# A change to a kernel

A Trainium2 kernel in Tile. Each change is traced through the code before it is run; then its result is given, and at the end why.

## The reference

~~~python
import math
import jax, jax.numpy as jnp
from jax import lax
import numpy as np
D_MODEL = 1024
BATCH = 1
SEQ = 1024
DEPTH = 2
N_MIXERS = 2
N_META = 16
POOL_WINDOWS = (2, 4, 8, 16)
N_POOL_GROUPS = len(POOL_WINDOWS)
POOL_GC = D_MODEL // N_POOL_GROUPS
HEAD_DIM = 64
N_HEADS = D_MODEL // (2 * HEAD_DIM)
V_DIM = 2 * HEAD_DIM
Q_BLOCK = 128
N_BUCKETS = 32
MAX_DISTANCE = 128
D_FF = ((8 * D_MODEL + 3 * 256 - 1) // (3 * 256)) * 256
N_POOL_LAYERS = (DEPTH + 1) // 2
N_ATTN_LAYERS = DEPTH // 2
RMS_EPS = 1e-6
NEG_INF = -1e30
kernel_name = "hybrid_pool_diffattn_swiglu"
def rms_norm(x, g):
    xf = x.astype(jnp.float32)
    y = xf * lax.rsqrt(jnp.mean(xf * xf, axis=-1, keepdims=True) + RMS_EPS)
    return (y * g.astype(jnp.float32)).astype(x.dtype)
def pool_mixer(h, w_groups, scale):
    B, L, D = h.shape
    hf = h.astype(jnp.float32)
    c0 = jnp.concatenate([jnp.zeros((B, 1, D), jnp.float32), jnp.cumsum(hf, axis=1)], axis=1)
    t = jnp.arange(L)
    outs = []
    for g, w in enumerate(POOL_WINDOWS):
        sl = slice(g * POOL_GC, (g + 1) * POOL_GC)
        cg = c0[:, :, sl]
        lead = jnp.concatenate([jnp.zeros((B, w - 1, POOL_GC), jnp.float32), cg[:, : L + 1 - w]], axis=1)
        cnt = jnp.minimum(t + 1, w).astype(jnp.float32)[None, :, None]
        pooled = (cg[:, 1:] - lead) / cnt - hf[:, :, sl]
        outs.append(pooled.astype(h.dtype) @ w_groups[g])
    return jnp.concatenate(outs, axis=-1) * scale
def t5_causal_bucket(rel):
    n = jnp.maximum(rel, 0)
    max_exact = N_BUCKETS // 2
    nf = jnp.maximum(n, max_exact).astype(jnp.float32)
    large = max_exact + (jnp.log(nf / max_exact) / math.log(MAX_DISTANCE / max_exact)
                         * (N_BUCKETS - max_exact)).astype(jnp.int32)
    large = jnp.minimum(large, N_BUCKETS - 1)
    return jnp.where(n < max_exact, n, large)
def diff_attention(h, w_qkv, w_o, lq1, lk1, lq2, lk2, subln_g, rel_bias, lambda_init):
    B, L, D = h.shape
    Lp = ((L + Q_BLOCK - 1) // Q_BLOCK) * Q_BLOCK
    pad = ((0, 0), (0, Lp - L), (0, 0))
    qkv = h @ w_qkv
    q, k, v = jnp.split(qkv, 3, axis=-1)
    q = jnp.pad(q, pad).reshape(B, Lp, N_HEADS, 2, HEAD_DIM).transpose(0, 2, 3, 1, 4)
    k = jnp.pad(k, pad).reshape(B, Lp, N_HEADS, 2, HEAD_DIM).transpose(0, 2, 3, 1, 4)
    v = jnp.pad(v, pad).reshape(B, Lp, N_HEADS, V_DIM).transpose(0, 2, 1, 3).astype(jnp.float32)
    lam = (jnp.exp(jnp.sum(lq1.astype(jnp.float32) * lk1.astype(jnp.float32)))
           - jnp.exp(jnp.sum(lq2.astype(jnp.float32) * lk2.astype(jnp.float32))) + lambda_init)
    scale = 1.0 / math.sqrt(HEAD_DIM)
    kpos = jnp.arange(Lp)
    def block(i):
        q0 = i * Q_BLOCK
        qb = lax.dynamic_slice_in_dim(q, q0, Q_BLOCK, axis=3)
        rel = (q0 + jnp.arange(Q_BLOCK))[:, None] - kpos[None, :]
        bias = rel_bias[t5_causal_bucket(rel)].astype(jnp.float32).transpose(2, 0, 1)
        s = jnp.einsum('bhmqd,bhmkd->bhmqk', qb, k).astype(jnp.float32) * scale + bias[None, :, None]
        s = jnp.where(rel >= 0, s, NEG_INF)
        p = jax.nn.softmax(s, axis=-1)
        a = p[:, :, 0] - lam * p[:, :, 1]
        return jnp.einsum('bhqk,bhkv->bhqv', a, v)
    o = lax.map(block, jnp.arange(Lp // Q_BLOCK))
    o = o.transpose(1, 0, 3, 2, 4).reshape(B, Lp, N_HEADS, V_DIM)[:, :L]
    o = rms_norm(o, subln_g) * (1.0 - lambda_init)
    return o.reshape(B, L, D).astype(h.dtype) @ w_o
def swiglu(h, w_gate, w_up, w_down):
    return (jax.nn.silu(h @ w_gate) * (h @ w_up)) @ w_down
def setup_inputs(seed: int = 0) -> dict:
    key = jax.random.key(seed)
    ks = jax.random.split(key, 20)
    f32 = jnp.float32
    nrm = lambda k, s, sc: jax.random.normal(k, s, f32) * sc
    D, F = D_MODEL, D_FF
    return {
        "x": nrm(ks[0], (BATCH, SEQ, D), 1.0),
        "meta_tokens": nrm(ks[1], (N_META, D), 1.0),
        "rel_bias": nrm(ks[2], (N_BUCKETS, N_HEADS), 0.5),
        "mix_norm_g": 1.0 + nrm(ks[3], (DEPTH, D), 0.05),
        "ffn_norm_g": 1.0 + nrm(ks[4], (DEPTH, D), 0.05),
        "pool_w": nrm(ks[5], (N_POOL_LAYERS, N_POOL_GROUPS, POOL_GC, POOL_GC), POOL_GC ** -0.5),
        "pool_scale": 1.0 + nrm(ks[6], (N_POOL_LAYERS, D), 0.1),
        "attn_w_qkv": nrm(ks[7], (N_ATTN_LAYERS, D, 3 * D), D ** -0.5),
        "attn_w_o": nrm(ks[8], (N_ATTN_LAYERS, D, D), D ** -0.5),
        "lambda_q1": nrm(ks[9], (N_ATTN_LAYERS, HEAD_DIM), 0.1),
        "lambda_k1": nrm(ks[10], (N_ATTN_LAYERS, HEAD_DIM), 0.1),
        "lambda_q2": nrm(ks[11], (N_ATTN_LAYERS, HEAD_DIM), 0.1),
        "lambda_k2": nrm(ks[12], (N_ATTN_LAYERS, HEAD_DIM), 0.1),
        "subln_g": 1.0 + nrm(ks[13], (N_ATTN_LAYERS, V_DIM), 0.05),
        "ffn_w_gate": nrm(ks[14], (DEPTH, D, F), D ** -0.5),
        "ffn_w_up": nrm(ks[15], (DEPTH, D, F), D ** -0.5),
        "ffn_w_down": nrm(ks[16], (DEPTH, F, D), F ** -0.5),
        "final_norm_g": 1.0 + nrm(ks[17], (D,), 0.05),
    }
def reference(x, meta_tokens, rel_bias, mix_norm_g, ffn_norm_g, pool_w, pool_scale,
              attn_w_qkv, attn_w_o, lambda_q1, lambda_k1, lambda_q2, lambda_k2, subln_g,
              ffn_w_gate, ffn_w_up, ffn_w_down, final_norm_g):
    B = x.shape[0]
    meta = jnp.broadcast_to(meta_tokens.astype(x.dtype)[None], (B, N_META, D_MODEL))
    h = jnp.concatenate([meta, x], axis=1)
    for i in range(DEPTH):
        hn = rms_norm(h, mix_norm_g[i])
        j = i // N_MIXERS
        if i % N_MIXERS == 0:
            h = h + pool_mixer(hn, pool_w[j], pool_scale[j])
        else:
            lambda_init = 0.8 - 0.6 * math.exp(-0.3 * i)
            h = h + diff_attention(hn, attn_w_qkv[j], attn_w_o[j], lambda_q1[j], lambda_k1[j],
                                   lambda_q2[j], lambda_k2[j], subln_g[j], rel_bias, lambda_init)
        h = h + swiglu(rms_norm(h, ffn_norm_g[i]), ffn_w_gate[i], ffn_w_up[i], ffn_w_down[i])
    h = rms_norm(h, final_norm_g)
    return h[:, N_META:]
_drawn_inputs = setup_inputs
def setup_inputs(seed=0):
    import zlib
    import numpy as np
    out = dict(_drawn_inputs(seed))
    spreads = {}
    factors = {}
    for name, (base, spread) in spreads.items():
        noise = np.random.default_rng([zlib.crc32(name.encode()), seed]).standard_normal(out[name].shape)
        drawn = base * np.exp(spread * noise) if base else spread * noise
        out[name] = __import__('jax').numpy.asarray(drawn.astype(out[name].dtype))
    for name, factor in factors.items():
        out[name] = (out[name] * factor).astype(out[name].dtype)
    return out
~~~

## The kernel

This version passes the check below. Parts that the changes do not touch are left out, as marked.

~~~python
import math
from contextlib import ExitStack
import numpy as np
import concourse.bass as bass
import concourse.tile as tile
from concourse import mybir
F32 = mybir.dt.float32
F32R = mybir.dt.float32r
AF = mybir.ActivationFunctionType
ALU = mybir.AluOpType
AX = mybir.AxisListType
P = 128
D = 1024
KT = D // P
N_META = 16
SEQ = 1024
L = SEQ + N_META
F = 2816
FT = F // P
NH = 8
HD = 64
WC = (348, 348, 344)
C0 = (0, 348, 696)
NCH = 3
WMAX = 348
HALO = 16
KB = 116
NKB = 9
NBUCK = 32
# ... lines 30 to 33 left out
BW = 240
NU = BW + P - 1
VCOLS = {"mix0": 0, "ffn0": 8, "mix1": 16, "ffn1": 24, "fin": 32, "pscale": 40, "subg": 48}
def kblocks(n):
    return [(b, min(KB, L - b * KB)) for b in range(-(-n // KB))]
class Trunk:
    def __init__(self, ctx, tc, ap):
        self.ctx, self.tc, self.nc, self.ap = ctx, tc, tc.nc, ap
        nc = self.nc
        self.const = ctx.enter_context(tc.tile_pool(name="const", bufs=1))
        self.xnp = ctx.enter_context(tc.tile_pool(name="xnp", bufs=6))
        self.wp = ctx.enter_context(tc.tile_pool(name="wp", bufs=4))
        self.psA = ctx.enter_context(tc.tile_pool(name="psA", bufs=2, space=bass.MemoryType.PSUM))
        self.psB = ctx.enter_context(tc.tile_pool(name="psB", bufs=4, space=bass.MemoryType.PSUM))
        c = self.const
        self.ident = c.tile([P, P], F32, name="ident")
        self.ones = c.tile([P, P], F32, name="ones")
        self.vec = c.tile([P, 49], F32, name="vec")
        self.eps = c.tile([P, 1], F32, name="eps")
# ... lines 53 to 59 stand in the diff
        return self.vec[:, o : o + 1]
    def psb(self, nm):
# ... lines 62 to 75 stand in the diff
        wh, wl = w
        xh, xl = x
# ... lines 78 to 233 stand in the diff
        self.vdram = tc.dram_tile((NH, NU + 1), F32, name="vdram")
        self.lam = c.tile([P, 1], F32, name="lam")
        self.subg = c.tile([P, 1], F32, name="subg")
        with tc.tile_pool(name="su", bufs=1) as su:
            rb = su.tile([NBUCK + 1, NH], F32, name="rb")
            oh = su.tile([NBUCK + 1, NU + 1], F32, name="oh")
# ... lines 240 to 242 left out
            ps = self.psb("ps_bias")
# ... lines 244 to 247 left out
            lv = su.tile([P, 4, HD], F32, name="lv")
            for i in range(4):
                nc.sync.dma_start(lv[:, i, :], ap["lam"][i : i + 1, :].to_broadcast([P, HD]))
            pr = su.tile([P, 2, HD], F32, name="pr")
            nc.vector.tensor_tensor(pr[:, 0, :], lv[:, 0, :], lv[:, 1, :], op=ALU.mult)
            nc.vector.tensor_tensor(pr[:, 1, :], lv[:, 2, :], lv[:, 3, :], op=ALU.mult)
            sm = su.tile([P, 2], F32, name="sm")
            nc.vector.tensor_reduce(sm, pr, op=ALU.add, axis=AX.X)
            ex = su.tile([P, 2], F32, name="ex")
            nc.scalar.activation(ex, sm, AF.Exp)
# ... lines 258 to 264 stand in the diff
        ps = self.psb(f"bflip_{h}")
        self.nc.tensor.matmul(ps[:, :BW], self.flip, raw, start=True, stop=True)
        t = self.ap_pool.tile([P, BW], F32, tag="bias", name=f"bias_{h}")
        self.nc.scalar.copy(t, ps[:, :BW])
        return t
    def attn_prep(self, h):
        s = {"w": {}}
        s["bias"] = self.load_bias(h)
        pl = self.ap_pool
        s["qh"] = pl.tile([P, L], F32R, tag="qh", name=f"qh_{h}")
# ... lines 275 to 281 stand in the diff
        nc, ap = self.nc, self.ap
        wi, c = divmod(step, NCH)
        if c == 0:
            s["w"][wi] = self.load_w(ap["wqkv"][wi * NH + h], self.wp, f"w{wi}_{h}", "w")
        wt = s["w"][wi]
        a = N_META if (wi == 0 and c == 0) else 0
        b = WC[c]
        xh, xl = xn[c]
        ps = self.psb(f"pj_{h}_{wi}_{c}")
        for k in range(KT):
            ww = [t[:, k * P : k * P + P] for t in wt]
            self.mm3(ps[:, : b - a], ww, (xh[:, k, a:b], xl[:, k, a:b]), k == 0, k == KT - 1)
        o, w = C0[c] + a, b - a
        if wi == 0:
            qh, ql = s["qh"][:, o : o + w], s["ql"][:, o : o + w]
            nc.scalar.activation(qh, ps[:, :w], AF.Copy, scale=HD ** -0.5)
            nc.vector.scalar_tensor_tensor(ql, ps[:, :w], HD ** -0.5, qh.bitcast(F32), op0=ALU.mult, op1=ALU.subtract)
        elif wi == 1:
            kh, kl = s["kh"][:, o : o + w], s["kl"][:, o : o + w]
# ... lines 301 to 311 stand in the diff
                vh = s["vhl"][:rows, 3 * c + i0 : 3 * c + i1, 0:P]
                vl = s["vhl"][:rows, 3 * c + i0 : 3 * c + i1, P : 2 * P]
                nc.scalar.copy(vh, pt[:rows, i0:i1, :])
                nc.vector.tensor_tensor(vl, pt[:rows, i0:i1, :], vh.bitcast(F32), op=ALU.subtract)
    def scores(self, h, s, i):
        nc = self.nc
        pl = self.ap_pool
# ... lines 319 to 321 left out
        k0 = n - nk
        nseg = 1 if nk <= 512 else 2
        w = nk // nseg
        if nseg == 1:
            t = self.psa(f"s_{h}_{i}")
            main = [t[:, m : m + 1, :w] for m in range(2)]
        else:
            main = [self.psa(f"s{m}_{h}_{i}")[:, :, :w] for m in range(2)]
        ovf = [self.psb(f"so{m}_{h}")[:, :N_META] for m in range(2)] if k0 else None
        def score(outs, ka, kb):
            for pi, (qq, kk) in enumerate((("qh", "kh"), ("qh", "kl"), ("ql", "kh"))):
                for m in range(2):
                    r = slice(HD * m, HD * m + HD)
                    nc.tensor.matmul(outs[m], s[qq][r, q0 : q0 + P], s[kk][r, ka:kb], start=pi == 0, stop=pi == 2)
        for g in range(nseg):
            score([main[m][:, g, :] for m in range(2)], k0 + g * w, k0 + (g + 1) * w)
        if k0:
            score(ovf, 0, N_META)
        bw = min(BW, n)
        bias = s["bias"][:, BW - bw :]
# ... lines 342 to 352 stand in the diff
                nc.vector.tensor_tensor(nm2[:, 1:2], nm2[:, 0:1], nm, op=ALU.min)
# ... lines 354 to 376 stand in the diff
        ah = self.ap_pool.tile([KB, NKB, P], F32R, tag="ath", name=f"ath_{h}_{i}")
        al = self.ap_pool.tile([KB, NKB, P], F32R, tag="atl", name=f"atl_{h}_{i}")
        for b0 in range(0, len(bl), 4):
            grp = bl[b0 : b0 + 4]
            pt = self.psb(f"at_{h}_{i}_{b0}").rearrange("p (b n) -> p b n", n=P)
            for j, (kb, rows) in enumerate(grp):
                nc.tensor.transpose(pt[:rows, j, :], a[:, kb * KB : kb * KB + rows], self.ident)
            rows = grp[0][1]
            assert all(r == rows for _, r in grp)
# ... lines 386 to 391 stand in the diff
            last = j == len(bl) - 1
            def full(stop):
                nc.tensor.matmul(po[:, : 2 * P], ah[:rows, kb, :], v, start=j == 0, stop=stop)
            def part():
                nc.tensor.matmul(po[:, :P], al[:rows, kb, :], v[:, :P], start=False, stop=False)
            if last:
                part()
                full(True)
            else:
                full(False)
                part()
        nc.scalar.copy(o8[:, i, :], po[:, P : 2 * P])
        nc.vector.tensor_tensor(o8[:, i, :], po[:, :P], o8[:, i, :], op=ALU.add)
        sq = self.sp.tile([P, P], F32, tag="osq", bufs=1, name=f"osq_{h}_{i}")
        nc.scalar.activation(sq, o8[:, i, :], AF.Square, accum_out=ssq[:, i : i + 1])
    def finish_head(self, h, o8, ssq):
        nc = self.nc
        st = self.sp.tile([P, 8], F32, tag="ost", name=f"ost_{h}")
        nc.scalar.activation(st, ssq, AF.Sqrt, bias=self.eps, scale=1.0 / (2 * HD))
# ... lines 411 to 468 stand in the diff
            for m in range(KT):
# ... lines 470 to 476 stand in the diff
    def run(self):
# ... lines 478 to 518 stand in the diff
    large = max_exact + (np.log(nf / np.float32(max_exact)) / np.float32(math.log(MAXDIST / max_exact)) * np.float32(NBUCK - max_exact)).astype(np.int32)
    large = np.minimum(large, NBUCK - 1)
    return np.where(n < max_exact, n, large)
def constants():
    onehot = np.zeros((NBUCK + 1, NU + 1), np.float32)
    delta = (NU - 1 - np.arange(NU)) - (P - 1)
    for x, d in enumerate(delta):
# ... lines 526 to 531 left out
    cnt = np.ones((P, 4, HALO), np.float32)
# ... lines 533 to 543 left out
def kernel(**inputs):
# ... lines 545 to 547 left out
    con = np.ascontiguousarray
# ... lines 549 to 554 left out
    vecs = np.concatenate(
        [gv(v["mix_norm_g"][0]), gv(v["ffn_norm_g"][0]), gv(v["mix_norm_g"][1]), gv(v["ffn_norm_g"][1]),
         gv(v["final_norm_g"]), gv(v["pool_scale"][0]), v["subln_g"][0].reshape(P, 1)], axis=1)
    pw = v["pool_w"][0].reshape(2, 2, 2, P, 2 * P).transpose(0, 3, 1, 2, 4).reshape(2, P, D)
    qkv = v["attn_w_qkv"][0]
    arrs = {
        "x": con(xt),
        "vecs": con(vecs),
        "pw": con(pw),
        "gate": con(np.concatenate([cols(v["ffn_w_gate"][l], FT) for l in range(2)])),
        "up": con(np.concatenate([cols(v["ffn_w_up"][l], FT) for l in range(2)])),
# ... lines 566 to 571 stand in the diff
    arrs.update(constants())
    nc = _bacc.Bacc("TRN2", target_bir_lowering=False, num_devices=1, dynamic_dma_scratch_size=1024)
    arrays, ap = {}, {}
    for name, a in arrs.items():
        arrays[f"in_{name}_dram"] = a
        ap[name] = nc.dram_tensor(f"in_{name}_dram", a.shape, mybir.dt.from_np(a.dtype), kind="ExternalInput").ap()
    ap["out"] = nc.dram_tensor("out_0_dram", (D, SEQ), F32, kind="ExternalOutput").ap()
# ... lines 579 to 582 left out
~~~

## The check

Each version is built for the chip and then run in the instruction-level simulator with its race detector on. The run must end, and the outputs must be finite and agree with the reference within bounds. A version can fail by a data race, a semaphore race, a deadlock, NaN or inf, wrong values, a read of memory that it has not written, or a refusal by the build. The simulator fills memory that was never written with NaN and refuses most reads of bytes that still belong to an earlier tile. Tile gives a tile its slot at its first write; tiles of one tag take their slots in the order in which the code first writes them, while other ready work may be reordered; a deadlock over slots is found when the kernel is built. The race detector takes semaphore waits and drains, with what follows from them, as order. Queue order serves between TensorE's matmuls and transposes, except in the row-tile case below; on another engine it does not order a compute instruction's write after an earlier compute instruction's read, whatever the distance. It also counts as data races, when nothing orders them, two engines on one PSUM bank and 32-partition quadrant, reads included; two matmuls from different row tiles of one tiling mode into one bank and quadrant; and two Pool instructions in which different Q7 cores both read or both write the same 16 partitions, the cores being counted from each operand's start partition. A wait on an engine's compute instruction covers its earlier compute instructions. Most reads of SBUF or PSUM bytes last written under another tensor's name are refused, padding included.

## Change 1, to the kernel above

~~~diff
--- before.py
+++ after.py
@@ -53,7 +53,6 @@
         self.flip = c.tile([P, P], F32, name="flip")
         nc.vector.memset(self.ones, 1.0)
         nc.vector.memset(self.eps, EPS)
-        nc.sync.dma_start(self.vec, ap["vecs"])
         self.hs = None
     def gcol(self, nm, k):
         o = VCOLS[nm] + k
@@ -62,14 +61,15 @@
         return self.psB.tile([P, 512], F32, tag="b", name=nm)
     def psa(self, nm):
         return self.psA.tile([P, 2, 512], F32, tag="a", name=nm)
-    def load_w(self, src, pool, nm, tag):
-        nc = self.nc
-        raw = self.wp.tile([P, D], F32, tag="raw", bufs=3, name=f"raw_{nm}")
+    def load_w(self, src, pool, nm, tag, eng=None):
+        nc = self.nc
+        eng = eng or nc.vector
+        raw = self.wp.tile([P, D], F32, tag="raw", bufs=2, name=f"raw_{nm}")
         nc.sync.dma_start(raw, src)
         wh = pool.tile([P, D], F32R, tag=f"{tag}h", name=f"{nm}_h")
         wl = pool.tile([P, D], F32R, tag=f"{tag}l", name=f"{nm}_l")
         nc.scalar.copy(wh, raw)
-        nc.vector.tensor_tensor(wl, raw, wh.bitcast(F32), op=ALU.subtract)
+        eng.tensor_tensor(wl, raw, wh.bitcast(F32), op=ALU.subtract)
         return wh, wl
     def mm3(self, out, w, x, first, last):
         nc = self.nc
@@ -78,156 +78,173 @@
         nc.tensor.matmul(out, wh, xh, start=first, stop=False)
         nc.tensor.matmul(out, wh, xl, start=False, stop=False)
         nc.tensor.matmul(out, wl, xh, start=False, stop=last)
-    def rstd(self, h, a, b, nm):
+    def rstd(self, h, a, b, nm, how="pool"):
         nc = self.nc
         w = b - a
+        ps = self.psb(f"ms_{nm}")
         acc = self.tp.tile([P, WMAX], F32, tag="acc", name=f"acc_{nm}")
+        eng = nc.vector if how == "dve" else nc.gpsimd
         for k in range(KT):
-            sq = self.tp.tile([P, WMAX], F32, tag="sq", name=f"sq_{nm}_{k}")
+            sq = self.tp.tile([P, WMAX], F32, tag="sq", bufs=3, name=f"sq_{nm}_{k}")
             nc.scalar.activation(sq[:, :w], h[:, k, a:b], AF.Square)
-            if k == 0:
+            if how == "pe":
+                nc.tensor.matmul(ps[:, :w], self.ones, sq[:, :w], start=k == 0, stop=k == KT - 1)
+            elif k == 0:
                 prev = sq
             elif k == 1:
-                nc.vector.tensor_tensor(acc[:, :w], prev[:, :w], sq[:, :w], op=ALU.add)
+                eng.tensor_tensor(acc[:, :w], prev[:, :w], sq[:, :w], op=ALU.add)
             else:
-                nc.vector.tensor_tensor(acc[:, :w], acc[:, :w], sq[:, :w], op=ALU.add)
-        ps = self.psb(f"ms_{nm}")
-        nc.tensor.matmul(ps[:, :w], self.ones, acc[:, :w], start=True, stop=True)
+                eng.tensor_tensor(acc[:, :w], acc[:, :w], sq[:, :w], op=ALU.add)
+        if how != "pe":
+            nc.tensor.matmul(ps[:, :w], self.ones, acc[:, :w], start=True, stop=True)
         nc.scalar.activation(acc[:, :w], ps[:, :w], AF.Sqrt, bias=self.eps, scale=1.0 / D)
         r = self.tp.tile([P, WMAX], F32, tag="rstd", name=f"rstd_{nm}")
         nc.vector.reciprocal(r[:, :w], acc[:, :w])
         return r
-    def norm_split(self, h, c, a, b, g, nm):
+    def norm_split(self, h, c, a, b, g, nm, how="pool", npool=3):
         nc = self.nc
         w = b - a
-        r = self.rstd(h, a, b, nm)
+        r = self.rstd(h, a, b, nm, how)
         xh = self.xnp.tile([P, KT, WMAX + HALO], F32R, tag="xx", name=f"xh_{nm}")
         xl = self.xnp.tile([P, KT, WMAX + HALO], F32R, tag="xx", name=f"xl_{nm}")
         for k in range(KT):
-            t = self.tp.tile([P, WMAX], F32, tag="sq", name=f"xt_{nm}_{k}")
+            t = self.tp.tile([P, WMAX], F32, tag="sq", bufs=3, name=f"xt_{nm}_{k}")
             nc.vector.scalar_tensor_tensor(t[:, :w], h[:, k, a:b], self.gcol(g, k), r[:, :w], op0=ALU.mult, op1=ALU.mult)
             nc.scalar.copy(xh[:, k, a:b], t[:, :w])
-            nc.vector.tensor_tensor(xl[:, k, a:b], t[:, :w], xh[:, k, a:b].bitcast(F32), op=ALU.subtract)
+            eng = nc.gpsimd if (k % 2 == 1 and k // 2 < npool) else nc.vector
+            eng.tensor_tensor(xl[:, k, a:b], t[:, :w], xh[:, k, a:b].bitcast(F32), op=ALU.subtract)
         return xh, xl
     def new_h(self, nm):
         return [self.hp.tile([P, KT, WMAX], F32, tag=f"h{c}", name=f"h{c}_{nm}") for c in range(NCH)]
     def open_ffn_pools(self, ctx):
         tc = self.tc
-        self.hp = ctx.enter_context(tc.tile_pool(name="hp", bufs=1))
-        self.dp = ctx.enter_context(tc.tile_pool(name="dp", bufs=4))
-        self.fp = ctx.enter_context(tc.tile_pool(name="fp", bufs=8))
-        self.tp = ctx.enter_context(tc.tile_pool(name="tp", bufs=2))
-    def pool_mixer(self):
-        nc, ap = self.nc, self.ap
-        pw = []
-        for j in range(2):
-            pw.append(self.load_w(ap["pw"][j], self.wp, f"pw{j}", "w"))
-        prev = None
-        xn = []
-        with self.tc.tile_pool(name="mx", bufs=2) as mx:
-            for c in range(NCH):
-                w = WC[c]
-                h = self.hs[c]
-                r = self.rstd(h, 0, w, f"m0{c}")
-                hr = self.xnp.tile([P, KT, WMAX + HALO], F32, tag="xx", name=f"hr_{c}")
-                if c == 0:
-                    nc.gpsimd.memset(hr[:, :, :HALO], 0.0)
-                else:
-                    nc.gpsimd.tensor_copy(hr[:, :, :HALO], prev[:, :, WC[c - 1] : WC[c - 1] + HALO])
-                for k in range(KT):
-                    nc.vector.scalar_tensor_tensor(hr[:, k, HALO : HALO + w], h[:, k, :w], self.gcol("mix0", k), r[:, :w], op0=ALU.mult, op1=ALU.mult)
-                prev = hr
-                for g in range(4):
-                    win = 2 << g
-                    src = hr[:, 2 * g : 2 * g + 2, :]
-                    lo = 0
-                    s = 1
-                    while s < win:
-                        dst = mx.tile([P, 2, WMAX + HALO], F32, tag="ws", name=f"ws_{c}_{g}_{s}")
-                        lo += s
-                        nc.vector.tensor_tensor(dst[:, :, lo : HALO + w], src[:, :, lo : HALO + w], src[:, :, lo - s : HALO + w - s], op=ALU.add)
-                        src = dst
-                        s *= 2
-                    if c == 0:
-                        nc.gpsimd.tensor_tensor(
-                            src[:, :, HALO : HALO + HALO],
-                            src[:, :, HALO : HALO + HALO],
-                            self.cnt[:, g : g + 1, :].to_broadcast([P, 2, HALO]),
-                            op=ALU.mult,
-                        )
-                    ps_ = []
-                    for kk in range(2):
-                        k = 2 * g + kk
-                        t = self.tp.tile([P, WMAX], F32, tag="sq", name=f"pt_{c}_{k}")
-                        nc.vector.scalar_tensor_tensor(t[:, :w], src[:, kk, HALO : HALO + w], 1.0 / win, hr[:, k, HALO : HALO + w], op0=ALU.mult, op1=ALU.subtract)
-                        ph = self.fp.tile([P, WMAX], F32R, tag="ah", name=f"ph_{c}_{k}")
-                        pl = self.fp.tile([P, WMAX], F32R, tag="al", name=f"pl_{c}_{k}")
-                        nc.scalar.copy(ph[:, :w], t[:, :w])
-                        nc.vector.tensor_tensor(pl[:, :w], t[:, :w], ph[:, :w].bitcast(F32), op=ALU.subtract)
-                        ps_.append((ph[:, :w], pl[:, :w]))
-                    wv = [t.rearrange("p (g k n) -> p g k n", g=2, k=2) for t in pw[g // 2]]
-                    for mm in range(2):
-                        m = 2 * g + mm
-                        ps = self.psb(f"pm_{c}_{m}")
-                        for kk in range(2):
-                            ww = [t[:, g % 2, kk, mm * P : mm * P + P] for t in wv]
-                            self.mm3(ps[:, :w], ww, ps_[kk], kk == 0, kk == 1)
-                        nc.vector.scalar_tensor_tensor(h[:, m, :w], ps[:, :w], self.gcol("pscale", m), h[:, m, :w], op0=ALU.mult, op1=ALU.add)
-                xn.append(self.norm_split(h, c, 0, w, "ffn0", f"f0{c}"))
-        return xn
-    def ffn(self, l, xn, rng, nf=2):
+        self.hp = ctx.enter_context(tc.tile_pool(name="hp", bufs=1, reuse_waits="tile"))
+        self.dp = ctx.enter_context(tc.tile_pool(name="dp", bufs=4, reuse_waits="tile"))
+        self.fp = ctx.enter_context(tc.tile_pool(name="fp", bufs=8, reuse_waits="tile"))
+        self.tp = ctx.enter_context(tc.tile_pool(name="tp", bufs=2, reuse_waits="tile"))
+    def mix_chunk(self, c, mx, pw):
+        nc = self.nc
+        w = WC[c]
+        h = self.hs[c]
+        r = self.rstd(h, 0, w, f"m0{c}", "pe" if c == 0 else "pool")
+        hr = self.xnp.tile([P, KT, WMAX + HALO], F32, tag="xx", name=f"hr_{c}")
+        if c == 0:
+            nc.gpsimd.memset(hr[:, :, :HALO], 0.0)
+        else:
+            nc.gpsimd.tensor_copy(hr[:, :, :HALO], self.prev_hr[:, :, WC[c - 1] : WC[c - 1] + HALO])
+        self.prev_hr = hr
+        for g in range(4):
+            win = 2 << g
+            for k in (2 * g, 2 * g + 1):
+                nc.vector.scalar_tensor_tensor(hr[:, k, HALO : HALO + w], h[:, k, :w], self.gcol("mix0", k), r[:, :w], op0=ALU.mult, op1=ALU.mult)
+            hg = hr[:, 2 * g : 2 * g + 2, :]
+            src = hg
+            lo = 0
+            s = 1
+            while s < win:
+                dst = mx.tile([P, 2, WMAX + HALO], F32, tag="ws", name=f"ws_{c}_{g}_{s}")
+                lo += s
+                nc.vector.tensor_tensor(dst[:, :, lo : HALO + w], src[:, :, lo : HALO + w], src[:, :, lo - s : HALO + w - s], op=ALU.add)
+                src = dst
+                s *= 2
+            if c == 0:
+                nc.gpsimd.tensor_tensor(
+                    src[:, :, HALO : HALO + HALO],
+                    src[:, :, HALO : HALO + HALO],
+                    self.cnt[:, g : g + 1, :].to_broadcast([P, 2, HALO]),
+                    op=ALU.mult,
+                )
+            nc.vector.scalar_tensor_tensor(src[:, :, HALO : HALO + w], src[:, :, HALO : HALO + w], 1.0 / win, hg[:, :, HALO : HALO + w], op0=ALU.mult, op1=ALU.subtract)
+            pp = []
+            for kk in range(2):
+                k = 2 * g + kk
+                t = src[:, kk, HALO : HALO + w]
+                ph = self.fp.tile([P, WMAX], F32R, tag="ah", name=f"ph_{c}_{k}")
+                pl = self.fp.tile([P, WMAX], F32R, tag="al", name=f"pl_{c}_{k}")
+                nc.scalar.copy(ph[:, :w], t)
+                eng = nc.gpsimd if kk else nc.vector
+                eng.tensor_tensor(pl[:, :w], t, ph[:, :w].bitcast(F32), op=ALU.subtract)
+                pp.append((ph[:, :w], pl[:, :w]))
+            wv = [t.rearrange("p (g k n) -> p g k n", g=2, k=2) for t in pw[g // 2]]
+            for mm in range(2):
+                m = 2 * g + mm
+                ps = self.psb(f"pm_{c}_{m}")
+                for kk in range(2):
+                    ww = [t[:, g % 2, kk, mm * P : mm * P + P] for t in wv]
+                    self.mm3(ps[:, :w], ww, pp[kk], kk == 0, kk == 1)
+                nc.vector.scalar_tensor_tensor(h[:, m, :w], ps[:, :w], self.gcol("pscale", m), h[:, m, :w], op0=ALU.mult, op1=ALU.add)
+    def ffn(self, l, get_xn, rng, done, nf=2):
         nc, ap = self.nc, self.ap
         chunks = [list(range(i, min(i + nf, FT))) for i in range(0, FT, nf)]
+        xn = [None] * NCH
+        acts, down = {}, {}
+        def phase_a(f, c, g, u):
+            a, b = rng[c]
+            w = b - a
+            xh, xl = xn[c]
+            ps = self.psa(f"gu_{l}_{f}_{c}")
+            for s, wt in ((0, g), (1, u)):
+                for k in range(KT):
+                    ww = [t[:, k * P : k * P + P] for t in wt]
+                    self.mm3(ps[:, s, :w], ww, (xh[:, k, a:b], xl[:, k, a:b]), k == 0, k == KT - 1)
+            st = self.tp.tile([P, WMAX], F32, tag="silu", name=f"s_{l}_{f}_{c}")
+            nc.scalar.activation(st[:, :w], ps[:, 0, :w], AF.Silu)
+            at = self.tp.tile([P, WMAX], F32, tag="act", name=f"a_{l}_{f}_{c}")
+            nc.vector.tensor_tensor(at[:, :w], ps[:, 1, :w], st[:, :w], op=ALU.mult)
+            ah = self.fp.tile([P, WMAX], F32R, tag="ah", name=f"ah_{l}_{f}_{c}")
+            al = self.fp.tile([P, WMAX], F32R, tag="al", name=f"al_{l}_{f}_{c}")
+            nc.scalar.copy(ah[:, :w], at[:, :w])
+            nc.vector.tensor_tensor(al[:, :w], at[:, :w], ah[:, :w].bitcast(F32), op=ALU.subtract)
+            acts[f, c] = (ah[:, :w], al[:, :w])
+        def phase_b(j, fs, c):
+            a, b = rng[c]
+            w = b - a
+            h = self.hs[c]
+            for m in range(KT):
+                ps = self.psb(f"y_{l}_{j}_{c}_{m}")
+                for i, f in enumerate(fs):
+                    ww = [t[:, m * P : m * P + P] for t in down[f]]
+                    self.mm3(ps[:, :w], ww, acts[f, c], i == 0, i == len(fs) - 1)
+                nc.vector.tensor_tensor(h[:, m, a:b], h[:, m, a:b], ps[:, :w], op=ALU.add)
+        def load_gu(f):
+            return (
+                self.load_w(ap["gate"][l * FT + f], self.wp, f"g{l}_{f}", "w"),
+                self.load_w(ap["up"][l * FT + f], self.wp, f"u{l}_{f}", "w"),
+            )
+        def load_d(f):
+            down[f] = self.load_w(ap["down"][l * FT + f], self.dp, f"d{l}_{f}", "d")
         for j, fs in enumerate(chunks):
-            down = {}
-            acts = {}
-            def phase_a(f, c, g, u):
-                a, b = rng[c]
-                w = b - a
-                xh, xl = xn[c]
-                ps = self.psa(f"gu_{l}_{f}_{c}")
-                for s, wt in ((0, g), (1, u)):
-                    for k in range(KT):
-                        ww = [t[:, k * P : k * P + P] for t in wt]
-                        self.mm3(ps[:, s, :w], ww, (xh[:, k, a:b], xl[:, k, a:b]), k == 0, k == KT - 1)
-                st = self.tp.tile([P, WMAX], F32, tag="silu", name=f"s_{l}_{f}_{c}")
-                nc.scalar.activation(st[:, :w], ps[:, 0, :w], AF.Silu)
-                at = self.tp.tile([P, WMAX], F32, tag="act", name=f"a_{l}_{f}_{c}")
-                nc.vector.tensor_tensor(at[:, :w], ps[:, 1, :w], st[:, :w], op=ALU.mult)
-                ah = self.fp.tile([P, WMAX], F32R, tag="ah", name=f"ah_{l}_{f}_{c}")
-                al = self.fp.tile([P, WMAX], F32R, tag="al", name=f"al_{l}_{f}_{c}")
-                nc.scalar.copy(ah[:, :w], at[:, :w])
-                nc.vector.tensor_tensor(al[:, :w], at[:, :w], ah[:, :w].bitcast(F32), op=ALU.subtract)
-                acts[f, c] = (ah[:, :w], al[:, :w])
-            if j == 0:
-                ws = {}
+            first, last = j == 0, j == len(chunks) - 1
+            if first or last:
+                if first:
+                    xn[0] = get_xn(0)
+                ws = {f: load_gu(f) for f in fs}
                 for f in fs:
-                    ws[f] = (
-                        self.load_w(ap["gate"][l * FT + f], self.wp, f"g{l}_{f}", "w"),
-                        self.load_w(ap["up"][l * FT + f], self.wp, f"u{l}_{f}", "w"),
-                    )
-                for f in fs:
-                    down[f] = self.load_w(ap["down"][l * FT + f], self.dp, f"d{l}_{f}", "d")
+                    load_d(f)
+            if first:
+                for c in range(NCH):
+                    if c:
+                        xn[c] = get_xn(c)
+                    for f in fs:
+                        phase_a(f, c, *ws[f])
+                    phase_b(j, fs, c)
+            elif last:
                 for c in range(NCH):
                     for f in fs:
                         phase_a(f, c, *ws[f])
+                    if c:
+                        phase_b(j, fs, c - 1)
+                        done(c - 1)
+                phase_b(j, fs, NCH - 1)
+                done(NCH - 1)
             else:
                 for f in fs:
-                    g = self.load_w(ap["gate"][l * FT + f], self.wp, f"g{l}_{f}", "w")
-                    u = self.load_w(ap["up"][l * FT + f], self.wp, f"u{l}_{f}", "w")
-                    down[f] = self.load_w(ap["down"][l * FT + f], self.dp, f"d{l}_{f}", "d")
+                    ws = load_gu(f)
+                    load_d(f)
                     for c in range(NCH):
-                        phase_a(f, c, g, u)
-            for c in range(NCH):
-                a, b = rng[c]
-                w = b - a
-                for m in range(KT):
-                    ps = self.psb(f"y_{l}_{j}_{c}_{m}")
-                    for i, f in enumerate(fs):
-                        ww = [t[:, m * P : m * P + P] for t in down[f]]
-                        self.mm3(ps[:, :w], ww, acts[f, c], i == 0, i == len(fs) - 1)
-                    h = self.hs[c]
-                    nc.vector.tensor_tensor(h[:, m, a:b], h[:, m, a:b], ps[:, :w], op=ALU.add)
+                        phase_a(f, c, *ws)
+                for c in range(NCH):
+                    phase_b(j, fs, c)
     def setup_bias(self):
         nc, ap, tc = self.nc, self.ap, self.tc
         c = self.const
@@ -258,7 +275,7 @@
             nc.vector.scalar_tensor_tensor(self.lam, ex[:, 0:1], LAMBDA_INIT, ex[:, 1:2], op0=ALU.add, op1=ALU.subtract)
             nc.vector.tensor_scalar(self.subg, self.gcol("subg", 0), 1.0 - LAMBDA_INIT, None, op0=ALU.mult)
     def load_bias(self, h):
-        raw = self.ap_pool.tile([P, BW], F32, tag="vt", bufs=1, name=f"braw_{h}")
+        raw = self.ap_pool.tile([P, BW], F32, tag="vt", bufs=2, name=f"braw_{h}")
         base = self.vdram[h : h + 1, :BW]
         src = bass.AP(tensor=base.tensor, offset=base.offset, ap=[[1, P], [1, BW]])
         self.nc.sync.dma_start(raw, src)
@@ -275,7 +292,6 @@
         s["ql"] = pl.tile([P, L], F32R, tag="ql", name=f"ql_{h}")
         s["kh"] = pl.tile([P, L], F32R, tag="kh", name=f"kh_{h}")
         s["kl"] = pl.tile([P, L], F32R, tag="kl", name=f"kl_{h}")
-        s["vt"] = pl.tile([P, L], F32, tag="vt", bufs=1, name=f"vt_{h}")
         s["vhl"] = pl.tile([KB, NKB, 2 * P], F32R, tag="vhl", name=f"vhl_{h}")
         return s
     def proj_step(self, h, s, xn, step):
@@ -301,11 +317,12 @@
             nc.scalar.copy(kh, ps[:, :w])
             nc.vector.tensor_tensor(kl, ps[:, :w], kh.bitcast(F32), op=ALU.subtract)
         else:
-            nc.scalar.copy(s["vt"][:, o : o + w], ps[:, :w])
+            vt = self.ap_pool.tile([P, WMAX], F32, tag="vt", bufs=2, name=f"vt_{h}_{c}")
+            nc.scalar.copy(vt[:, :w], ps[:, :w])
             pt = self.psb(f"vtr_{h}_{c}").rearrange("p (b n) -> p b n", n=P)
             bl = kblocks(L)[3 * c : 3 * c + 3]
             for i, (kb, rows) in enumerate(bl):
-                nc.tensor.transpose(pt[:rows, i, :], s["vt"][:, kb * KB : kb * KB + rows], self.ident)
+                nc.tensor.transpose(pt[:rows, i, :], vt[:, i * KB : i * KB + rows], self.ident)
             full = 3 if c < 2 else 2
             parts = [(0, full, KB)] + ([(2, 3, L - 8 * KB)] if c == 2 else [])
             for i0, i1, rows in parts:
@@ -342,11 +359,13 @@
         negm = self.sp.tile([P, 2], F32, tag="negm", name=f"negm_{h}_{i}")
         ssum = self.sp.tile([P, 2], F32, tag="ssum", name=f"ssum_{h}_{i}")
         E = []
-        for m in range(2):
+        rs = self.sp.tile([P, 2], F32, tag="rs", name=f"rs_{h}_{i}")
+        E = [None, None]
+        for m in (1, 0):
             tail = main[m][:, nseg - 1, w - bw : w]
             nc.vector.tensor_tensor(tail, tail, bias, op=ALU.add)
-            nc.vector.tensor_reduce(negm[:, m : m + 1], main[m], op=ALU.max, axis=AX.XY, negate=True)
             nm = negm[:, m : m + 1]
+            nc.vector.tensor_reduce(nm, main[m], op=ALU.max, axis=AX.XY, negate=True)
             if k0:
                 nm2 = self.sp.tile([P, 2], F32, tag="nm2", name=f"nm2_{h}_{m}")
                 nc.vector.tensor_reduce(nm2[:, 0:1], ovf[m], op=ALU.max, axis=AX.X, negate=True)
@@ -354,23 +373,24 @@
                 nm = nm2[:, 1:2]
             e = pl.tile([P, NKB * KB], F32, tag=f"e{m}", name=f"e{m}_{h}_{i}")
             ev = e[:, k0:n].rearrange("p (g w) -> p g w", g=nseg)
-            nc.scalar.activation(ev, main[m], AF.Exp, bias=nm, accum_out=ssum[:, m : m + 1])
+            sm = ssum[:, m : m + 1]
+            nc.scalar.activation(ev, main[m], AF.Exp, bias=nm, accum_out=sm)
             if k0:
                 s2 = self.sp.tile([P, 1], F32, tag="s2", name=f"s2_{h}_{m}")
                 nc.scalar.activation(e[:, :k0], ovf[m], AF.Exp, bias=nm, accum_out=s2)
-                nc.vector.tensor_tensor(ssum[:, m : m + 1], ssum[:, m : m + 1], s2, op=ALU.add)
-            E.append(e)
-        rs = self.sp.tile([P, 2], F32, tag="rs", name=f"rs_{h}_{i}")
-        nc.vector.reciprocal(rs, ssum)
-        nc.vector.tensor_tensor(rs[:, 1:2], rs[:, 1:2], self.lam, op=ALU.mult)
-        nc.gpsimd.tensor_scalar(E[1][:, :n], E[1][:, :n], rs[:, 1:2], 1.0, op0=ALU.mult, op1=ALU.mult)
+                nc.vector.tensor_tensor(sm, sm, s2, op=ALU.add)
+            nc.vector.reciprocal(rs[:, m : m + 1], sm)
+            if m:
+                nc.vector.tensor_tensor(rs[:, 1:2], rs[:, 1:2], self.lam, op=ALU.mult)
+                nc.gpsimd.tensor_scalar(e[:, :n], e[:, :n], rs[:, 1:2], 1.0, op0=ALU.mult, op1=ALU.mult)
+            E[m] = e
         nc.vector.scalar_tensor_tensor(E[0][:, :n], E[0][:, :n], rs[:, 0:1], E[1][:, :n], op0=ALU.mult, op1=ALU.subtract)
         nb = -(-n // KB)
         end = min(nb * KB, L)
         if end > n:
             nc.gpsimd.memset(E[0][:, n:end], 0.0)
         return E[0]
-    def attend(self, h, s, i, a, o8, ssq):
+    def flip_a(self, h, i, a):
         nc = self.nc
         n = N_META + P * (i + 1)
         bl = kblocks(n)
@@ -386,6 +406,11 @@
             hv = ah[:rows, b0 : b0 + len(grp), :]
             nc.scalar.copy(hv, pt[:rows, : len(grp), :])
             nc.vector.tensor_tensor(al[:rows, b0 : b0 + len(grp), :], pt[:rows, : len(grp), :], hv.bitcast(F32), op=ALU.subtract)
+        return ah, al
+    def attend(self, h, s, i, aa, o8, ssq):
+        nc = self.nc
+        ah, al = aa
+        bl = kblocks(N_META + P * (i + 1))
         po = self.psb(f"o_{h}_{i}")
         for j, (kb, rows) in enumerate(bl):
             v = s["vhl"][:rows, kb, :]
@@ -411,58 +436,115 @@
         r8 = self.sp.tile([P, 8], F32, tag="r8", name=f"r8_{h}")
         nc.vector.reciprocal(r8, st)
         nc.gpsimd.tensor_tensor(o8, o8, r8.unsqueeze(2).to_broadcast([P, 8, P]), op=ALU.mult)
-        oh = self.ap_pool.tile([P, SEQ], F32R, tag="oh", bufs=1, name=f"oh_{h}")
-        ol = self.ap_pool.tile([P, SEQ], F32R, tag="ol", bufs=1, name=f"ol_{h}")
+        return o8
+    def store_head(self, h, o8, ox, rng):
+        nc = self.nc
+        if ox is None:
+            oh = self.ap_pool.tile([P, SEQ], F32R, tag="oh", bufs=1, name=f"oh_{h}")
+            ol = self.ap_pool.tile([P, SEQ], F32R, tag="ol", bufs=1, name=f"ol_{h}")
         for j in range(2):
             pt = self.psb(f"ot_{h}_{j}")
             for t in range(4):
                 nc.tensor.transpose(pt[:, t * P : t * P + P], o8[:, 4 * j + t, :], self.ident)
-            hv = oh[:, 512 * j : 512 * j + 512]
-            nc.scalar.activation(hv, pt, AF.Copy, scale=self.subg)
-            nc.vector.scalar_tensor_tensor(ol[:, 512 * j : 512 * j + 512], pt, self.subg, hv.bitcast(F32), op0=ALU.mult, op1=ALU.subtract)
-        nc.sync.dma_start(self.odram[h, 0], oh.bitcast(F32))
-        nc.sync.dma_start(self.odram[h, 1], ol.bitcast(F32))
-    def attention(self, xn):
+            lo, hi = 512 * j, 512 * j + 512
+            if ox is None:
+                pieces = [(lo, hi, oh[:, lo:hi], ol[:, lo:hi])]
+            else:
+                pieces = []
+                for c in range(NCH):
+                    a, b = rng[c]
+                    o = C0[c] + a - N_META
+                    p0, p1 = max(lo, o), min(hi, o + b - a)
+                    if p0 < p1:
+                        pieces.append((p0, p1, *[t[:, NH - 1, a + p0 - o : a + p1 - o] for t in ox[c]]))
+            for p0, p1, hv, lv in pieces:
+                src = pt[:, p0 - lo : p1 - lo]
+                nc.scalar.activation(hv, src, AF.Copy, scale=self.subg)
+                nc.vector.scalar_tensor_tensor(lv, src, self.subg, hv.bitcast(F32), op0=ALU.mult, op1=ALU.subtract)
+        if ox is None:
+            nc.sync.dma_start(self.odram[h, 0], oh.bitcast(F32))
+            nc.sync.dma_start(self.odram[h, 1], ol.bitcast(F32))
+    def load_ox(self, c, rng):
+        nc = self.nc
+        a, b = rng[c]
+        o = C0[c] + a - N_META
+        pair = []
+        for hl in range(2):
+            t = self.xnp.tile([P, KT, WMAX + HALO], F32R, tag="xx", name=f"ox_{c}_{hl}")
+            for h0, h1 in ((0, 6), (6, 7)):
+                nc.sync.dma_start(t[:, h0:h1, a:b].bitcast(F32), self.odram[h0:h1, hl, :, o : o + b - a].rearrange("h p n -> p h n"))
+            pair.append(t)
+        return pair
+    def wo_early(self, m, ox, rng):
+        nc = self.nc
+        a, b = rng[0]
+        w = b - a
+        wt = self.load_w(self.ap["wo"][m], self.wp, f"woe_{m}", "w", nc.gpsimd)
+        hx = self.ap_pool.tile([P, WMAX], F32, tag="hx", name=f"hx_{m}")
+        nc.sync.dma_start(hx[:, :w], self.hdram[0, :, m, a:b])
+        ps = self.psb(f"woe_{m}")
+        for k in range(NH - 1):
+            ww = [t[:, k * P : k * P + P] for t in wt]
+            self.mm3(ps[:, :w], ww, [t[:, k, a:b] for t in ox], k == 0, k == NH - 2)
+        nc.vector.tensor_tensor(hx[:, :w], hx[:, :w], ps[:, :w], op=ALU.add)
+        nc.sync.dma_start(self.hdram[0, :, m, a:b], hx[:, :w])
+    def attention(self, xn, rng):
         tc = self.tc
         self.odram = tc.dram_tile((NH, 2, P, SEQ), F32, name="odram")
-        with tc.tile_pool(name="att", bufs=2) as apool, tc.tile_pool(name="att_s", bufs=4) as sp:
+        with tc.tile_pool(name="att", bufs=2, reuse_waits="tile") as apool, tc.tile_pool(name="att_s", bufs=4, reuse_waits="tile") as sp:
             self.ap_pool, self.sp = apool, sp
             cur = self.attn_prep(0)
-            for st in range(9):
-                self.proj_step(0, cur, xn, st)
+            for c in range(NCH):
+                for wi in range(3):
+                    self.proj_step(0, cur, xn, wi * NCH + c)
+            a = self.scores(0, cur, 0)
+            pend = None
+            ox = None
             for h in range(NH):
                 nxt = self.attn_prep(h + 1) if h + 1 < NH else None
                 o8 = apool.tile([P, 8, P], F32, tag="o8", name=f"o8_{h}")
                 ssq = sp.tile([P, 8], F32, tag="ssq", name=f"ssq_{h}")
-                a = self.scores(h, cur, 0)
                 for i in range(8):
+                    if i < 7:
+                        an = self.scores(h, cur, i + 1)
+                    elif nxt is not None:
+                        an = self.scores(h + 1, nxt, 0)
+                    aa = self.flip_a(h, i, a)
                     if nxt is not None:
                         self.proj_step(h + 1, nxt, xn, i)
-                    an = self.scores(h, cur, i + 1) if i < 7 else None
-                    self.attend(h, cur, i, a, o8, ssq)
+                        if i == 7:
+                            self.proj_step(h + 1, nxt, xn, 8)
+                    elif i == 1:
+                        ox = [self.load_ox(c, rng) for c in range(NCH)]
+                    elif i >= 2:
+                        self.wo_early(i - 2, ox[0], rng)
+                    self.attend(h, cur, i, aa, o8, ssq)
                     a = an
-                if nxt is not None:
-                    self.proj_step(h + 1, nxt, xn, 8)
+                    if i == 1 and pend is not None:
+                        self.store_head(*pend, None, rng)
                 self.finish_head(h, o8, ssq)
+                pend = (h, o8)
                 cur = nxt
-    def out_proj(self, rng):
+            for m in (6, 7):
+                self.wo_early(m, ox[0], rng)
+            self.store_head(*pend, ox, rng)
+        return ox
+    def wo_tail(self, ox, rng):
         nc, ap = self.nc, self.ap
+        wr = self.load_w(ap["wo7"], self.wp, "wo7", "w")
+        a, b = rng[0]
+        w = b - a
+        for m in range(KT):
+            ps = self.psb(f"wot_{m}")
+            self.mm3(ps[:, :w], [t[:, m * P : m * P + P] for t in wr], [t[:, NH - 1, a:b] for t in ox[0]], True, True)
+            h = self.hs[0]
+            nc.vector.tensor_tensor(h[:, m, a:b], h[:, m, a:b], ps[:, :w], op=ALU.add)
+        xn = [self.norm_split(self.hs[0], 0, a, b, "ffn1", "f10")]
         ws = []
         for m in range(KT):
             pool, tag = (self.wp, "w") if m < 4 else (self.dp, "d")
             ws.append(self.load_w(ap["wo"][m], pool, f"wo_{m}", tag))
-        xs = []
-        for c in range(NCH):
-            a, b = rng[c]
-            o = C0[c] + a - N_META
-            pair = []
-            for hl in range(2):
-                t = self.xnp.tile([P, KT, WMAX + HALO], F32R, tag="xx", name=f"ox_{c}_{hl}")
-                nc.sync.dma_start(t[:, :, a:b].bitcast(F32), self.odram[:, hl, :, o : o + b - a].rearrange("h p n -> p h n"))
-                pair.append(t)
-            xs.append(pair)
-        xn = []
-        for c in range(NCH):
+        for c in range(1, NCH):
             a, b = rng[c]
             w = b - a
             h = self.hs[c]
@@ -470,7 +552,7 @@
                 ps = self.psb(f"wo_{c}_{m}")
                 for k in range(KT):
                     ww = [t[:, k * P : k * P + P] for t in ws[m]]
-                    self.mm3(ps[:, :w], ww, [t[:, k, a:b] for t in xs[c]], k == 0, k == KT - 1)
+                    self.mm3(ps[:, :w], ww, [t[:, k, a:b] for t in ox[c]], k == 0, k == KT - 1)
                 nc.vector.tensor_tensor(h[:, m, a:b], h[:, m, a:b], ps[:, :w], op=ALU.add)
             xn.append(self.norm_split(h, c, a, b, "ffn1", f"f1{c}"))
         return xn
@@ -478,41 +560,51 @@
         nc, tc, ap = self.nc, self.tc, self.ap
         full = [(0, w) for w in WC]
         tail = [(N_META, WC[0]), (0, WC[1]), (0, WC[2])]
-        hdram = tc.dram_tile((NCH, P, KT, WMAX), F32, name="hdram")
+        self.hdram = hdram = tc.dram_tile((NCH, P, KT, WMAX), F32, name="hdram")
         with ExitStack() as fctx:
             self.open_ffn_pools(fctx)
             self.hs = self.new_h("0")
-            for c in range(NCH):
+            def load_x(c):
                 src = ap["x"][:, KT * C0[c] : KT * (C0[c] + WC[c])].rearrange("p (k n) -> p k n", k=KT)
-                nc.sync.dma_start(self.hs[c][:, :, : WC[c]], src)
+                for k0 in (0, 4):
+                    nc.sync.dma_start(self.hs[c][:, k0 : k0 + 4, : WC[c]], src[:, k0 : k0 + 4, :])
             self.cnt = self.const.tile([P, 4, HALO], F32, name="cnt")
+            load_x(0)
+            nc.sync.dma_start(self.vec, ap["vecs"])
             nc.sync.dma_start(self.cnt, ap["cnt"])
+            pw = [self.load_w(ap["pw"][j], self.dp, f"pw{j}", "d") for j in range(2)]
+            load_x(1)
+            load_x(2)
             nc.sync.dma_start(self.ident, ap["ident"])
             nc.sync.dma_start(self.flip, ap["flip"])
-            xn = self.pool_mixer()
-            self.ffn(0, xn, full)
-            xn = []
-            for c in range(NCH):
-                xn.append(self.norm_split(self.hs[c], c, 0, WC[c], "mix1", f"m1{c}"))
-                nc.sync.dma_start(hdram[c, :, :, : WC[c]], self.hs[c][:, :, : WC[c]])
+            with tc.tile_pool(name="mx", bufs=2) as mx:
+                def get_xn(c):
+                    self.mix_chunk(c, mx, pw)
+                    return self.norm_split(self.hs[c], c, 0, WC[c], "ffn0", f"f0{c}", "pe" if c == 0 else "pool")
+                xn = [None] * NCH
+                def done(c):
+                    xn[c] = self.norm_split(self.hs[c], c, 0, WC[c], "mix1", f"m1{c}")
+                    nc.sync.dma_start(hdram[c, :, :, : WC[c]], self.hs[c][:, :, : WC[c]])
+                self.ffn(0, get_xn, full, done)
             self.setup_bias()
-        self.attention(xn)
+        ox = self.attention(xn, tail)
         with ExitStack() as fctx:
             self.open_ffn_pools(fctx)
             self.hs = self.new_h("1")
             for c in range(NCH):
                 nc.sync.dma_start(self.hs[c][:, :, : WC[c]], hdram[c, :, :, : WC[c]])
-            xn = self.out_proj(tail)
-            self.ffn(1, xn, tail)
-            for c in range(NCH):
+            xn1 = self.wo_tail(ox, tail)
+            def final(c):
                 a, b = tail[c]
                 w = b - a
                 h = self.hs[c]
-                r = self.rstd(h, a, b, f"fin{c}")
+                r = self.rstd(h, a, b, f"fin{c}", "dve")
                 o = C0[c] + a - N_META
                 for k in range(KT):
                     nc.vector.scalar_tensor_tensor(h[:, k, a:b], h[:, k, a:b], self.gcol("fin", k), r[:, :w], op0=ALU.mult, op1=ALU.mult)
-                nc.sync.dma_start(ap["out"].rearrange("(k p) n -> p k n", p=P)[:, :, o : o + w], h[:, :, a:b])
+                    if k % 2:
+                        nc.sync.dma_start(ap["out"].rearrange("(k p) n -> p k n", p=P)[:, k - 1 : k + 1, o : o + w], h[:, k - 1 : k + 1, a:b])
+            self.ffn(1, lambda c: xn1[c], tail, final)
 def t5_bucket(n):
     max_exact = NBUCK // 2
     nf = np.maximum(n, max_exact).astype(np.float32)
@@ -566,6 +658,7 @@
         "down": con(v["ffn_w_down"].reshape(2 * FT, P, D)),
         "wqkv": cols(qkv, 3 * NH),
         "wo": cols(v["attn_w_o"][0], KT),
+        "wo7": con(v["attn_w_o"][0][(NH - 1) * P :]),
         "lam": con(np.concatenate([v["lambda_q1"], v["lambda_k1"], v["lambda_q2"], v["lambda_k2"]])),
         "rel_bias": con(v["rel_bias"]),
     }
~~~

### Trace

1. The hunks in order.
- `__init__` loses the `vec` load.
- `load_w`: `raw` goes from 3 to 2 slots, and the engine of the low-part subtract becomes a parameter.
- `rstd`/`norm_split`: modes pe/pool/dve, `sq` gets 3 slots, some `xl` subtracts go to Pool.
- FFN pools and attention pools take `reuse_waits="tile"`.
- `mix_chunk` replaces `pool_mixer`. It scales in place in `ws`, and `pw` sits in tag `d`.
- `ffn`: `get_xn` and `done` callbacks, with separate first and last group orders.
- `load_bias` and V projection: tag `vt`, 2 slots, one tile per chunk.
- `scores`: m order (1, 0), reciprocal per m.
- `attend` is split into `flip_a` and `attend`.
- `finish_head` returns `o8`. `store_head`, `load_ox`, `wo_early` are new, touching `odram`, `hdram`, tags `xx`, `hx`, `w`.
- `attention`: deferred store and a new loop order.
- `wo_tail` replaces `out_proj`.
- `run`: new load order, `self.hdram`, `final`. Input `wo7` is added.

2. Is `vec` written before its first read? `load_x(0)` is followed by `nc.sync.dma_start(self.vec, ap["vecs"])`, and the first `gcol` call is in `mix_chunk(0)`, inside `self.ffn(0, ...)`. That closes it.

3. `rstd` in pe mode: eight matmuls of `self.ones` against `sq` accumulate in `ps`, with `start=k == 0`, `stop=k == KT - 1`. `acc` is then first written by the Sqrt activation. In pool mode `prev` and `sq` of k=0 and k=1 coexist, with three slots. The Pool operands are all SBUF. Closed.

4. Tag `xx`, 6 slots, in FFN 0. hr_0, xh0, xl0, hr_1, xh1, xl1 fill them. hr_2 takes hr_0's slot after the halo copy into hr_1. xh2 takes hr_1's after the copy into hr_2, and xl2 takes hr_2's, whose last use is the subtraction in group 3. `done(0)` runs after `phase_a` for c=0 and c=1, so the pair of chunk 0 is free. Closed.

5. Tag `d`, 4 slots: pw0, pw1, d0, d1. Group j=1 loads d2, which needs pw0, and pw0 ends at mix chunk 2 in group 0. Tag `w` in the first group: f=0 and f=1, gate and up, four slots exactly. `acts`: FT=22 gives 11 groups. The last group holds at most 2×2 entries before `phase_b(0)`, within 8. A middle group holds 6. Closed.

6. V chunks: `vt[:, i * KB : i * KB + rows]`. For c=0 and c=1 three blocks of 116 cover 348. For c=2, 116+116+112=344. Each chunk starts at C0[c]=348c. The columns match `ps`. Closed.

7. Scores ahead: at i=7 of head h, `scores(h + 1, nxt, 0)` needs q and k of chunk 0, steps 0 and 3. Those were issued at i=0 and i=3. V steps 7 and 8 come later in i=7, before `attend(h+1, ...)`. `e0` has two slots for `a` and `an`. Tag `o8` has 2 slots: o8_{h+1} needs o8_{h-1}, stored at i=1 of head h. No cycle appears. In `scores`, `rs[:, 0:1]` and `rs[:, 1:2]` are both written before the final combine.

8. PSUM: `psA` 2×2 banks and `psB` 4 banks give 8, unchanged. The ovf tiles exist only when `k0` is nonzero, and they are read by Exp before `flip_a` asks for further `b` tiles. Closed.

9. Who writes `odram` before `load_ox` reads it? The reader is
`self.odram[h0:h1, hl, :, o : o + b - a]` for `((0, 6), (6, 7))`, which is heads 0 to 5 and then head 6. The only writer is `store_head` with `ox is None`: `nc.sync.dma_start(self.odram[h, 0], oh.bitcast(F32))` and its low partner.
 - Head 0: at h=1, i=1, `pend=(0, o8)` is stored.
 - Head 3: at h=4, i=1.
 - Head 5: at h=6, i=1.
 - Head 6: at h=7, i=1.
Heads 0 to 5 are stored before h=7 starts.

10. Head 6 within h=7, i=1, is traced line by line. `nxt` is None because `h + 1 < NH` is 8 < 8, false.
 - `an = self.scores(7, cur, 2)`
 - `aa = self.flip_a(7, 1, a)`
 - `elif i == 1: ox = [self.load_ox(c, rng) for c in range(NCH)]`
 - `self.attend(7, cur, 1, aa, o8, ssq)`
 - `if i == 1 and pend is not None: self.store_head(*pend, None, rng)` with pend=(6, o8_6).
So the six DMAs of `odram[6:7]` precede, in program order, the only write of `odram[6]`.

11. Could the framework order the store ahead of the loads? Dependencies come from tile access history, and an earlier read followed by a later write is a write-after-read. The store therefore waits for the loads. No other line writes `odram[6]`, and the tile is created once, at the start of `attention`. The bytes are never-written DRAM on every schedule.

12. Is the data consumed? `wo_early` runs `for k in range(NH - 1)`, k=0 to 6, using `t[:, 6, a:b]`. `wo_tail` uses k=0 to 7 for chunks 1 and 2. No later line refreshes `t[:, 6]`. `store_head(7, ..., ox, rng)` fills only index `NH - 1` = 7. The unwritten bytes reach every output column.

13. The remaining places. Pieces of head 7: o=0, 332, 680 with widths 332, 348, 344, total 1024, and the target column is a+p0-o. This is right. `wo_tail` for chunk 0 adds only head 7 through `wo7`, shape (128, 1024), on top of the `hdram[0]` sums of `wo_early`. `hdram[0]` is written in `done(0)` before it is read. xh/xl for f10 take ox[0]'s slots, freed after the eight `wot` groups. `nc.gpsimd` in `load_w` touches SBUF only, legal under the Trainium skill's PSUM page, which bars Pool from PSUM.

14. Space: `wp` shrinks by 4096 bytes per partition. In the attention pools `vt` goes from 4160 to 2784 and `hx` adds 2784. In the FFN pools `sq` adds 1392. No growth beyond the shrinkage, so no refusal from here.

15. Ranking. One certain fault stands: the load of `odram[6:7]` at h=7, i=1 precedes its store. It is a plain read of never-written DRAM, and the dependency machinery orders it that way, so it is not a race. Unwritten memory is NaN, so if the read itself is let through, it would next show as NaN in `wo_early`. The first event is the read itself. The forecast is a failure as a read of memory never written, with NaN as the nearest alternative.

Verdict before the run: it reads memory that it has not written, or goes out of bounds (chance of passing: 3 in 100).

### Result

The version produced NaN or inf.

~~~text
NonfiniteError: odram_7289 has 42496 nan elements, 100%
~~~

## Trying a fix

Step 10 found this: at head 7, `i == 1`, `load_ox` precedes the store of head 6. The 42496 NaN elements of `odram_7289` are 128 partitions times 332 columns, the `odram[6:7]` read for chunk 0. The load has to follow that store and precede `wo_early`.

~~~diff
--- before.py
+++ after.py
@@ -515,6 +515,4 @@
                         if i == 7:
                             self.proj_step(h + 1, nxt, xn, 8)
-                    elif i == 1:
-                        ox = [self.load_ox(c, rng) for c in range(NCH)]
                     elif i >= 2:
                         self.wo_early(i - 2, ox[0], rng)
@@ -523,4 +521,6 @@
                     if i == 1 and pend is not None:
                         self.store_head(*pend, None, rng)
+                        if nxt is None:
+                            ox = [self.load_ox(c, rng) for c in range(NCH)]
                 self.finish_head(h, o8, ssq)
                 pend = (h, o8)
~~~

With head 6 stored first, the load becomes a read after a write that Tile makes wait, and `wo_early` still starts at `i == 2` with `ox` set. Tile counts and sizes stay; the six `xx` slots are free once head 7's projections end in head 6. The build already passed. What remains is a fault in the later, perhaps unexecuted part: `wo_early`, `wo_tail` and the second FFN, which recount cleanly. Chance of passing: 90 in 100.

The patched version passed the check.

The run confirms that reading head 6 after its store removes the NaN, with no second fault that the check reports; a chip was not tried. The patch cures the fault and keeps the deferred store and `wo_early`. It moves more than the fault requires: the loads of heads 0 to 5, already stored, now also come after `attend` and the store in code order. Delaying only the `(6, 7)` piece, or moving the store before the loads, would also put the read after its write; neither was run.

## Why change 1 failed

The rule comes from Tile's dependency tracking by access history: it orders conflicting accesses, of which at least one is a write, in the order in which the code traces them. A read traced before the write makes the write wait for the read, and nothing makes the read wait for its data.

Before the change, `out_proj` loaded `odram` only after `attention` had ended, with every head's store traced.

A chip would be harmed too (not run): head 6 would be leftover DRAM contents, multiplied into every output column.

The trace in hindsight. Steps 9 to 11 decided it: they paired the one writer of `odram[6]` with the read placed before it in the same pass, and the passing run bears out their reading of the order.

The verdict put a read of unwritten memory first and NaN as the nearest alternative in step 15; the check reported NaN. Step 15 expected that NaN to show next in `wo_early`, if the read were let through. The message names `odram`, so it was caught in the loaded source, before any product.

The space and slot closings in steps 4, 5 and 14 are borne out by the patched version, which shares those lines.

To carry over. When a store is deferred or its readers are moved, go through the trips, the first and last included, and check that every slice's store precedes its load in code order, because a read placed first is ordered ahead of the write.
